# A change to a kernel

A Trainium2 kernel in raw Bass. Each change is traced through the code before it is run; then its result is given, and at the end why.

## The inputs

From the reference program:

~~~python
D_MODEL = 1024
BATCH = 1
SEQ = 256
DEPTH = 2
HEAD_DIM = 64
QBLOCK = 128
A_HEADS = 8
A_KV = 2
A_WINDOW = 128
B_HEADS = 8
B_KV = 2
CMP_BLOCK = 32
CMP_STRIDE = 16
CMP_HIDDEN = 128
SEL_BLOCK = 64
SEL_TOPN = 16
B_WINDOW = 512
SEL_QCHUNK = 16
C_HEADS = 8
BRANCH_WIDTH = 512
N_BRANCH = 3
REL_BUCKETS = 32
REL_MAX_DIST = 128
D_FF = 2816
FFN_RES = 0.5
N_SUB = 3
EPS = 1e-6
IN_WIDTH = (A_HEADS + 2 * A_KV) * HEAD_DIM + (B_HEADS + 6 * B_KV) * HEAD_DIM + 3 * B_HEADS + 3 * C_HEADS * HEAD_DIM + N_BRANCH * D_MODEL
kernel_name = "hybrid_gated_swa_nsa_stickbreak_macaron"
_drawn_inputs = setup_inputs
def setup_inputs(seed: int = 0) -> dict:
    key = jax.random.key(seed)
    ks = jax.random.split(key, 20)
    f32 = jnp.float32
    def nrm(k, shape, scale):
        return jax.random.normal(k, shape, f32) * scale
    D = D_MODEL
    return {
        "x": nrm(ks[0], (BATCH, SEQ, D), 1.0),
        "c": nrm(ks[1], (BATCH, D), 1.0),
        "rel_bias": nrm(ks[2], (REL_BUCKETS, A_HEADS + B_HEADS), 0.5),
        "ada_w": nrm(ks[3], (DEPTH, D, N_SUB * 3 * D), 0.5 * D ** -0.5),
        "ada_b": nrm(ks[4], (DEPTH, N_SUB * 3 * D), 0.02),
        "ln_pre": 1.0 + nrm(ks[5], (DEPTH, N_SUB, D), 0.02),
        "ln_post": 1.0 + nrm(ks[6], (DEPTH, N_SUB, D), 0.02),
        "ffn_w_gate": nrm(ks[7], (DEPTH, 2, D, D_FF), D ** -0.5),
        "ffn_w_up": nrm(ks[8], (DEPTH, 2, D, D_FF), D ** -0.5),
        "ffn_w_down": nrm(ks[9], (DEPTH, 2, D_FF, D), D_FF ** -0.5),
        "w_in": nrm(ks[10], (DEPTH, D, IN_WIDTH), D ** -0.5),
        "attn_sinks": nrm(ks[11], (DEPTH, A_HEADS), 1.0),
        "cmp_pos": nrm(ks[12], (DEPTH, 2, CMP_BLOCK, HEAD_DIM), 0.1),
        "cmp_w1": nrm(ks[13], (DEPTH, 2, CMP_BLOCK * HEAD_DIM, CMP_HIDDEN), (CMP_BLOCK * HEAD_DIM) ** -0.5),
        "cmp_w2": nrm(ks[14], (DEPTH, 2, CMP_HIDDEN, HEAD_DIM), CMP_HIDDEN ** -0.5),
        "w_branch": nrm(ks[15], (DEPTH, N_BRANCH, BRANCH_WIDTH, D), BRANCH_WIDTH ** -0.5),
        "w_out": nrm(ks[16], (DEPTH, D, D), D ** -0.5),
    }
def setup_inputs(seed=0):
    import zlib
    import numpy as np
    out = dict(_drawn_inputs(seed))
    spreads = {}
    factors = {'ln_pre': 4.462, 'ln_post': 5.434, 'attn_sinks': 5.002, 'cmp_pos': 4.661}
    for name, (base, spread) in spreads.items():
        noise = np.random.default_rng([zlib.crc32(name.encode()), seed]).standard_normal(out[name].shape)
        drawn = base * np.exp(spread * noise) if base else spread * noise
        out[name] = __import__('jax').numpy.asarray(drawn.astype(out[name].dtype))
    for name, factor in factors.items():
        out[name] = (out[name] * factor).astype(out[name].dtype)
    return out
~~~

## The kernel

This version passes the check below. Parts that the changes do not touch are left out, as marked.

~~~python
from contextlib import ExitStack
import concourse.bass as bass
from concourse import mybir
F32 = mybir.dt.float32
F32R = mybir.dt.float32r
ACT = mybir.ActivationFunctionType
ALU = mybir.AluOpType
AX = mybir.AxisListType
P = 128
D = 1024
S = 256
DEPTH = 2
DH = 64
HEADS = 8
HPG = 4
FF = 2816
NSUB = 3
# ... lines 18 to 23 left out
KC = D // P
# ... lines 25 to 28 left out
FB = 256
FSTEPS = FF // FB
# ... lines 31 to 43 stand in the diff
NJ = len(JOBS)
def job_slots(step):
    if 3 <= step <= 6:
        first = 2 * (step - 3)
    elif 9 <= step <= 16:
        first = HEADS + 2 * (step - 9)
# ... lines 50 to 59 left out
def trunk_program(nc, A, out):
    ctx = ExitStack()
    with ctx:
        def sb(name, shape, dt=F32):
            return ctx.enter_context(nc.sbuf_tensor(name, shape, dt))
        def sem(name):
            return ctx.enter_context(nc.semaphore(name))
# ... lines 67 to 74 left out
        g_raw = sb("g_raw", [P, KC, 24])
        g_hi = sb("g_hi", [P, KC, 24], F32R)
        g_lo = sb("g_lo", [P, KC, 24], F32R)
        bias = sb("bias", [P, 2 * HEADS, 2 * P])
# ... lines 79 to 85 stand in the diff
        cmp_01 = sb("cmp_01", [P, TOK, NCMP])
        ln_t = sb("ln_t", [P, 2, DEPTH * NSUB * KC])
        adab_t = sb("adab_t", [P, DEPTH * NSUB * 24])
        pos_t = sb("pos_t", [DH, DEPTH, 2 * CMP_BLOCK])
# ... lines 90 to 99 stand in the diff
        hid = sb("hid", [P, 2, 2, NCMP])
        hid_v = sb("hid_v", [P, 2, 4, 32])
# ... lines 102 to 111 left out
        def region(at, *shape, parts=P):
            n = 1
            for d_ in shape:
                n *= d_
            v = arena[0:parts, at:at + n]
            if len(shape) == 2:
                return v.rearrange("p (a b) -> p a b", b=shape[1])
            if len(shape) == 3:
                return v.rearrange("p (a b c) -> p a b c", b=shape[1], c=shape[2])
            return v
        ada_acc = region(0, 2 * MOD)
        ada_raw = region(2 * MOD, 4, D)
        ffn_a = region(12288, TOK, FB)
        ffn_s = region(12800, TOK, FB)
# ... lines 126 to 131 stand in the diff
        junk = region(11264, D)
        o_ = 4096
        aq = region(o_, 4, S); o_ += 1024
        ak = region(o_, 2, S); o_ += 512
        bq = region(o_, 4, S); o_ += 1024
        bks = region(o_, 2, S); o_ += 512
# ... lines 138 to 151 left out
        ps = ctx.enter_context(nc.psum_tensor("ps", [P, 8, 512], F32))
        GU, TB, MODB = 4, 6, 7
# ... lines 154 to 159 left out
        setup_in = [sem(f"setup_in{i}") for i in range(4)]
# ... lines 161 to 164 left out
        unit_used = sem("unit_used")
        ada_full = [sem(f"ada_full{i}") for i in range(4)]
# ... lines 167 to 174 stand in the diff
        mod_ready = sem("mod_ready")
        gt_ps = sem("gt_ps")
        gt_ready = sem("gt_ready")
# ... lines 178 to 204 left out
        hid_ps = sem("hid_ps")
# ... lines 206 to 214 left out
        sc_done = sem("sc_done")
# ... lines 216 to 230 left out
        m_ps = sem("m_ps")
        mhi_ready = sem("mhi_ready")
        mlo_ready = sem("mlo_ready")
        act_own = sem("act_own")
        dve_own = sem("dve_own")
        setup_pe = sem("setup_pe")
        setup_dve = sem("setup_dve")
        scratch_out = sem("scratch_out")
        out_sem = sem("out_sem")
        def branch_in(i, c, ts=slice(0, S)):
# ... lines 241 to 244 left out
        class Own:
            def __init__(self, eng, s):
                self.eng, self.s, self.n, self.base = eng, s, 0, 0
            def end(self):
                assert self.n < OWN
                self.eng.sem_inc(self.s, OWN - self.n)
            def done(self, ins):
                ins.then_inc(self.s, 1)
                self.n += 1
                self.eng.wait_ge(self.s, self.base + self.n)
        block = ctx.enter_context(nc.Block())
        def used(l, k):
            return l * LAYER_UNITS + k + RING + 1
# ... lines 258 to 264 stand in the diff
            return arena[:, at:at + 4 * w].rearrange("p (c n) -> p c n", n=w)
        def ada_before(l, f, j):
            return (l * 2 + f) * KC * ADA_STEPS + (j - 1) * KC
        def unit_parts(k, l, j):
# ... lines 269 to 271 left out
            if 0 <= q < FFN_UNITS:
                kind, j = j
                if kind == "D":
                    rows = A["ffn_w_down"][l, f, bass.ds(j * FB, FB), :].rearrange("(c p) n -> p c n", p=P)
# ... lines 276 to 283 left out
            if v_ < QKV_UNITS:
                col = 256 * v_ if v_ < 8 else GATE_COL + 24 + 256 * (v_ - 8)
                v = r.rearrange("p (c n) -> p c n", n=256)
                src = A["w_in"][l, :, col:col + 256].rearrange("(c p) n -> p c n", p=P)
                return [(v[:, 4 * i:4 * i + 4], src[:, 4 * i:4 * i + 4]) for i in range(2)]
            v_ -= QKV_UNITS
            if v_ < 18:
                i, half, part = v_ // 6, v_ // 3 % 2, v_ % 3
                v = r.rearrange("p (c n) -> p c n", n=512)
                if part < 2:
                    c0 = MERGE_COL + i * D + half * 512
                    src = A["w_in"][l, part * 512:part * 512 + 512, c0:c0 + 512]
                else:
                    src = A["w_branch"][l, i, :, half * 512:half * 512 + 512]
                src = src.rearrange("(c p) n -> p c n", p=P)
                return [(v[:, 2 * e:2 * e + 2], src[:, 2 * e:2 * e + 2]) for e in range(2)]
            v_ -= 18
            rows = A["w_out"][l, v_ * 256:v_ * 256 + 256, :].rearrange("(c p) n -> p c n", p=P)
# ... lines 302 to 304 left out
        def _(sp):
# ... lines 306 to 319 left out
            sp.dma_start(arena[0:48, 12544:12544 + P],
                         A["ln_post"].rearrange("l s (c p) -> (l s c) p", p=P)).then_inc(setup_in[0], 16)
            sp.dma_start(arena[0:72, 12672:12672 + 2 * P].rearrange("r (l p) -> r l p", p=P),
                         A["ada_b"].rearrange("l (r p) -> r l p", p=P)).then_inc(setup_in[0], 16)
            sp.dma_start(arena[0:DH, 12928:12928 + 2 * DH].rearrange("r (l d) -> r l d", d=DH),
                         A["cmp_pos"].rearrange("l k j d -> (k j) l d")).then_inc(setup_in[0], 16)
            sp.dma_start(w_raw[:, 0, 1536:1536 + P], A["k_flip"]).then_inc(flip_in, 16)
# ... lines 327 to 333 left out
            for i in range(2):
                sp.dma_start(w_raw[:, 1 + i, :].rearrange("p (h n) -> p h n", n=256),
                             bass.AP(tensor=sc.tensor, offset=i * 8 * 384, ap=[[1, P], [384, 8], [1, 256]])).then_inc(setup_in[2], 16)
            sp.dma_start(x[:, :, :], A["x"][0].rearrange("(t p) d -> p t d", p=P)).then_inc(x_in, 16)
            for n in range(8, 16):
                first_modulation(n)
            for dst, src in ((neg_tri, "k_negtri"), (causal01, "k_causal01"), (causal_neg, "k_causalneg")):
                sp.dma_start(dst[:, :], A[src]).then_inc(const_in, 16)
            sp.dma_start(cmp_neg[:, :, :], A["k_cmpneg"]).then_inc(const_in, 16)
            sp.dma_start(cmp_01[:, :, :], A["k_cmp01"]).then_inc(const_in, 16)
            sp.dma_start(sink[:, :, :].rearrange("p l h -> p (l h)"),
                         A["attn_sinks"].rearrange("l h -> (l h)").unsqueeze(0).to_broadcast([P, DEPTH * HEADS])).then_inc(const_in, 16)
            sp.wait_ge(setup_pe, 12)
            def load(l, k, j=None):
                sp.wait_ge(lo_ready, unit_of(l, k) + 1)
                for dst, src in unit_parts(k, l, j):
                    sp.dma_start(dst, src).then_inc(raw_full[k % RING], 16)
            def ffn(l, f):
# ... lines 352 to 387 stand in the diff
                                cs = slice(8 * half, 8 * half + 8)
                                sp.dma_start(w1[:, e, cs], rows[:, cs]).then_inc(w1_in, 16)
                        for e in range(2):
                            sp.dma_start(w2k[:, e, :], A["cmp_w2"][l, 0]).then_inc(w1_in, 16)
# ... lines 392 to 404 stand in the diff
            pool.memset(cmp_p[:, :, :], 0.0).then_inc(setup_in[3], 1)
            for n in range(16, 24):
                pool.wait_ge(ada_done, n - 3)
                k = n % KC
                pool.dma_start(ada_raw[:, n % 4, :], A["ada_w"][0, k * P:k * P + P, 2 * D:3 * D]).then_inc(ada_gate[n % 4], 16)
        @block.scalar
        def _(act):
            own = Own(act, act_own)
# ... lines 413 to 423 left out
            def split_h(l, s):
                for q in range(4):
                    act.wait_ge(h32_ready, (l * NSUB + s) * 4 + q + 1)
                    act.activation(h_hi[:, 2 * q:2 * q + 2, :], hbuf[:, 2 * q:2 * q + 2, :], ACT.Copy).then_inc(hhi_ready, 1)
            def rms_of_y(l, s):
                own.done(act.activation(jst[:, 0, 11:12], eps_t[:, 0:1], ACT.Sqrt))
                for t in range(TOK):
                    if t == 0:
                        act.wait_ge(y_half, l * NSUB + s + 1)
# ... lines 433 to 438 left out
            def ffn(l, f):
                k0 = f * (FFN_UNITS + MIX_UNITS)
                def step(j, end, units):
                    n = (l * 2 + f) * FSTEPS
                    for t in range(TOK):
                        if t == 0:
                            act.wait_ge(gu_done, n + j + 1)
                        else:
                            act.wait_ge(unit_used, used(l, k0) + end)
                        act.activation(ffn_s[:, t, :], ps[:, GU + t, 0:FB], ACT.Silu).then_inc(silu_done, 1)
                    units(0)
                    units(1)
                    act.wait_ge(at_ps, n + j + 1)
                    act.activation(act_hi[:, 0, 0:2, :], ps[:, TB, :].rearrange("p (a b) -> p a b", b=S),
                                   ACT.Copy).then_inc(ahi_ready, 1)
                    units(2)
# ... lines 455 to 462 left out
                def next_units(i):
# ... lines 464 to 523 left out
            with act.Fori(0, DEPTH) as l:
# ... lines 525 to 588 left out
                rms_of_y(l, 2)
                own.end()
        @block.vector
        def _(dve):
            own = Own(dve, dve_own)
            def lo_parts(l, k):
                u = unit_of(l, k)
# ... lines 596 to 623 stand in the diff
                    own.done(dve.reciprocal(stat[:, t:t + 1], stat[:, 2 + t:3 + t]))
                    dve.tensor_scalar(out=xs[:, t, :], in0=x[:, t, :], scalar1=stat[:, t:t + 1], scalar2=None,
                                      op0=ALU.mult).then_inc(xs_ready, 1)
            def norm_h(l, s):
                for q in range(4):
                    dve.wait_ge(h_ps, (l * NSUB + s) * 4 + q + 1)
                    for c in (2 * q, 2 * q + 1):
                        ins = dve.tensor_scalar(out=hbuf[:, c, :], in0=ps[:, HB[q], (c % 2) * S:(c % 2) * S + S],
                                                scalar1=mod_a[:, s, c:c + 1], scalar2=modc[:, s, c:c + 1],
                                                op0=ALU.mult, op1=ALU.add)
# ... lines 634 to 637 left out
            def low_h(l, s, q):
                dve.wait_ge(hhi_ready, (l * NSUB + s) * 4 + q + 1)
                dve.tensor_tensor(h_lo[:, 2 * q:2 * q + 2, :], hbuf[:, 2 * q:2 * q + 2, :],
                                  h_hi[:, 2 * q:2 * q + 2, :].bitcast(F32), ALU.subtract).then_inc(hlo_ready, 1)
            def gate_copy(l, s):
                dve.wait_ge(g_ps, l * NSUB + s + 1)
                own.done(dve.tensor_copy(gate_sb, ps[:, GU:GU + 2, :]))
            def residual(l, s):
                for t in range(TOK):
                    dve.wait_ge(yrms_done, (l * NSUB + s) * 2 + t + 1)
# ... lines 648 to 651 left out
                    dve.tensor_tensor(x[:, t, :], x[:, t, :], xs[:, t, :], ALU.add).then_inc(x_done, 1)
            def ffn(l, f):
                k0 = f * (FFN_UNITS + MIX_UNITS)
                def step(j, units, sums=lambda pair: None):
                    n = (l * 2 + f) * FSTEPS
                    for t in range(TOK):
                        dve.wait_ge(silu_done, n * 2 + j * 2 + t + 1)
                        dve.tensor_tensor(ffn_a[:, t, :], ffn_s[:, t, :], ps[:, GU + t, FB:2 * FB], ALU.mult).then_inc(act_done, 1)
                    sums(0)
                    units(0)
                    sums(1)
                    units(1)
                    dve.wait_ge(ahi_ready, n + j + 1)
                    dve.tensor_tensor(act_lo[:, 0, 0:2, :], ps[:, TB, :].rearrange("p (a b) -> p a b", b=S),
                                      act_hi[:, 0, 0:2, :].bitcast(F32), ALU.subtract).then_inc(alo_ready, 1)
                    sums(2)
# ... lines 668 to 673 stand in the diff
                        dve.wait_ge(hi_ready, unit_of(l, k) + j * 3 + 1)
                        dve.tensor_tensor(w_lo[:, k % RING, :], w_raw[:, k % RING, :], w_hi[:, k % RING, :].bitcast(F32),
                                          ALU.subtract).then_inc(lo_ready, 1)
                    def sums(pair):
                        if ada and f == 0:
# ... lines 679 to 683 left out
                def ada_sum(j, pair):
                    w = ada_width(f)
                    acc = ada_acc[:, bass.ds((j - 1) * w, w)]
                    half = pair // 2
                    src = ada_view(f, half)
                    if pair % 2 == 0:
                        dve.wait_ge(ada_half[half], ((l * 2 + f) * ADA_STEPS + j) * 16)
                    for c in (2 * (pair % 2), 2 * (pair % 2) + 1):
# ... lines 692 to 694 left out
                        else:
                            dve.wait_ge(ada_sums, ada_before(l, f, j) + k + SUMS_AHEAD)
                            ins = dve.scalar_tensor_tensor(out=acc, in0=src[:, c], scalar=c_act[:, k:k + 1], in1=acc,
                                                           op0=ALU.mult, op1=ALU.add)
                        ins.then_inc(ada_sums, 1)
                with dve.Fori(1, ADA_STEPS + 1) as j:
                    loop_step(j, True)
                with dve.Fori(ADA_STEPS + 1, FSTEPS - 1) as j:
                    loop_step(j, False)
                def next_units(i):
                    if f == 0:
                        lo_parts(l, k0 + FFN_UNITS + i)
# ... lines 707 to 713 stand in the diff
                    return
                b = n % 2
                st = jst[:, b, :]
                row = bias[:, h if kind == "a" else HEADS + h, :]
                dve.wait_ge(sc_done, l * NJ + n + 1)
                dve.tensor_tensor(job_s[:, b, 0:P], ps[:, SB + b, 0:P], row[:, P:2 * P], ALU.add)
                dve_read = dve.tensor_tensor(job_s[:, b, P:3 * P], ps[:, SB + b, P:3 * P], row, ALU.add)
                dve_read.then_inc(s_read, 1)
                dve.wait_ge(s_read, l * NJ + n + 1)
                dve.tensor_reduce(st[:, 0:1], job_s[:, b, 0:P], axis=AX.X, op=ALU.max)
                own.done(dve.tensor_reduce(st[:, 1:2], job_s[:, b, P:3 * P], axis=AX.X, op=ALU.max))
                if kind == "a":
                    dve.tensor_scalar(out=st[:, 2:4], in0=st[:, 0:2], scalar1=sink[:, bass.ds(l, 1), h], scalar2=-1.0,
                                      op0=ALU.max, op1=ALU.mult).then_inc(s_ready, 1)
                else:
                    dve.tensor_scalar(out=st[:, 2:4], in0=st[:, 0:2], scalar1=-1.0, scalar2=None,
                                      op0=ALU.mult).then_inc(s_ready, 1)
            def middle(l, n):
# ... lines 732 to 734 left out
                dve.wait_ge(front_done, l * NJ + n + 1)
                if kind == "c":
                    if n >= 26:
                        dve.wait_ge(mid_done, l * NJ + n - 1)
# ... lines 739 to 741 left out
                    dve.wait_ge(s_read, l * NJ + n + 1)
                    dve.tensor_tensor(job_p[:, b, :], job_p[:, b, :], causal01[:, :], ALU.mult).then_inc(p_ready, 1)
# ... lines 744 to 747 left out
                if kind != "a":
                    c0 = HEADS * (1 if kind == "slc" else 2) + h
# ... lines 750 to 781 left out
            dve.wait_ge(setup_in[1], 32)
# ... lines 783 to 786 left out
            dve.wait_ge(setup_in[3], 6)
            def first_sum(n):
# ... lines 789 to 794 left out
                if n:
                    dve.wait_ge(ada_done, n)
# ... lines 797 to 801 left out
                ins.then_inc(ada_done, 1)
# ... lines 803 to 811 left out
                first_sum(n)
            dve.wait_ge(x_in, 16)
            dve.wait_ge(const_in, 6 * 16)
            for k in range(RING):
                lo_parts(0, k)
# ... lines 817 to 840 stand in the diff
                        bank = ps[:, QB + v % 2, :]
                        if v == 5:
# ... lines 843 to 853 left out
                    if v == 5:
                        dve.wait_ge(q_out_dve, l * 4 + 2)
                        for e in range(2):
                            for half in range(2):
                                for g in range(2):
                                    a0 = kvin[:, e, g, :]
                                    src = bass.AP(tensor=a0.tensor, offset=a0.offset + half,
# ... lines 861 to 880 left out
                    if v == 8:
# ... lines 882 to 893 left out
                        dve.tensor_tensor(cp, cp, cst[:, 0, :].unsqueeze(2).to_broadcast([P, 16, NCMP]), ALU.subtract).then_inc(cs_ready, 1)
# ... lines 895 to 909 left out
                        dve.tensor_tensor(cp, cp, cst[:, 2, :].unsqueeze(2).to_broadcast([P, 16, NCMP]), ALU.mult).then_inc(cp_ready, 1)
                    if 14 <= v < 32 and (v - 14) % 3 == 2:
                        it = (v - 14) // 3
                        i, half = it // 2, it % 2
                        for t in range(TOK):
# ... lines 915 to 920 left out
                            if i == 0:
                                dve.tensor_tensor(m, mg[:, t, :], branch_out(it, t), ALU.mult).then_inc(br_read, 1)
                            else:
                                dve.tensor_tensor(mg[:, t, :], mg[:, t, :], branch_out(it, t), ALU.mult).then_inc(dve_own, 1)
                                own.n += 1
# ... lines 926 to 931 stand in the diff
                            lo, hi = ((act_lo[:, 1, 2 * q:2 * q + 2, :], act_hi[:, 1, 2 * q:2 * q + 2, :]) if v == 30 else
# ... lines 933 to 939 stand in the diff
                scale_x(l, 2)
                norm_h(l, 2)
                ffn(l, 1)
                gate_copy(l, 2)
# ... lines 944 to 946 left out
        def _(pe):
# ... lines 948 to 951 left out
                return pe.matmul(out_, ll, rh, start=False, stop=last, skip_group_check=True)
            def w_part(k, width):
# ... lines 954 to 967 stand in the diff
                    for q in range(4):
                        for c in (2 * q, 2 * q + 1):
                            ins = pe.transpose(ps[:, HB[q], (c % 2) * S + t * P:(c % 2) * S + t * P + P],
                                               xs[:, t, c * P:c * P + P], ident[:, :])
                        if t == TOK - 1:
                            ins.then_inc(h_ps, 1)
            def wait_h(l, s, c):
# ... lines 975 to 984 stand in the diff
                n = (l * 2 + f) * FSTEPS
# ... lines 986 to 1024 left out
                gate_up(k0, 0, 0, 0, first=True)
                gate_up(k0 + 1, 1, 0, 0)
# ... lines 1027 to 1033 stand in the diff
                    gate_up(k0, 1, j, j)
# ... lines 1035 to 1047 stand in the diff
                po = DH * (h % 2)
                g = h // HPG
# ... lines 1050 to 1053 left out
                if n >= 2:
                    pe.wait_ge(s_read, l * NJ + n - 1)
                S_ = ps[:, SB + b, :]
                if kind == "c":
                    q, k = cq[hs, h // 2, :], ck[hs, h // 2, :]
                    pe.matmul(S_[:, 0:S], k[:, 0:P], q, start=True, stop=True)
                    pe.matmul(S_[:, S:S + P], k[:, P:2 * P], q[:, P:2 * P], start=True, stop=True).then_inc(sc_done, 1)
# ... lines 1061 to 1064 left out
                pe.matmul(S_[:, P:3 * P], q[:, P:2 * P], k, start=True, stop=True).then_inc(sc_done, 1)
            def middle(l, n):
# ... lines 1067 to 1070 left out
                pe.wait_ge(p_ready, l * NJ + n + 1)
                if n >= 1:
                    if JOBS[n - 1][0] == "c":
                        pe.wait_ge(mask_done, l * HEADS + n - 24)
                    else:
                        pe.wait_ge(pt_ready, l * NJ + n)
# ... lines 1077 to 1090 left out
            def values(l, n):
# ... lines 1092 to 1096 left out
                done = {"a": 0, "slc": 4, "win": 4, "c": 8}[kind] + h // 2
# ... lines 1098 to 1125 left out
            pe.wait_ge(setup_in[3], 5)
            pe.transpose(ps[:, 0, 0:KC], arena[0:KC, 12288:12288 + P], ident[0:KC, 0:KC]).then_inc(setup_pe, 1)
# ... lines 1128 to 1132 left out
            pe.wait_ge(setup_in[0], 64)
            for i in range(2):
                pe.transpose(ps[:, 1, 64 * i:64 * i + 48], arena[0:48, 12416 + P * i:12416 + P * i + P], ident[0:48, 0:48]).then_inc(setup_pe, 1)
            for i in range(2):
                pe.transpose(ps[:, 1, 128 + P * i:128 + P * i + 72], arena[0:72, 12672 + P * i:12672 + P * i + P], ident[0:72, 0:72]).then_inc(setup_pe, 1)
            for i in range(2):
                pe.transpose(ps[0:DH, 1, 384 + DH * i:384 + DH * i + DH], arena[0:DH, 12928 + DH * i:12928 + DH * i + DH],
                             ident[0:DH, 0:DH]).then_inc(setup_pe, 1)
            pe.wait_ge(flip_in, 16)
            pe.wait_ge(setup_in[2], 32)
# ... lines 1143 to 1148 left out
                ins.then_inc(setup_pe, 1)
            pe.wait_ge(setup_act, 4)
# ... lines 1151 to 1172 stand in the diff
                    if v < QKV_UNITS:
                        if v >= 2:
# ... lines 1175 to 1249 left out
                    if v == 6:
# ... lines 1251 to 1256 left out
                        ins.then_inc(hid_ps, 1)
# ... lines 1258 to 1283 left out
                    if v == 9:
                        pe.wait_ge(cp_ready, l + 1)
                        for i in range(4):
                            ins = pe.transpose(ps[:, MB + 1, i * P:i * P + P],
# ... lines 1288 to 1293 stand in the diff
                            for c in (2 * q, 2 * q + 1):
                                for t in range(TOK):
                                    ch = c + (4 if v == 32 else 0)
                                    ins = pe.transpose(ps[:, MID + q, (c % 2) * S + t * P:(c % 2) * S + t * P + P],
                                                       merged[:, t, ch * P:ch * P + P], ident[:, :])
# ... lines 1299 to 1306 left out
    before = (p[:, None] < p[None, :]).astype(np.float32)
# ... lines 1308 to 1325 left out
def kernel(x, c, rel_bias, ada_w, ada_b, ln_pre, ln_post, ffn_w_gate, ffn_w_up, ffn_w_down,
# ... lines 1327 to 1335 left out
    arrays, A = {}, {}
    for name, a in {**given, **constants()}.items():
        a = np.ascontiguousarray(a)
        arrays["in_" + name] = a
        A[name] = nc.dram_tensor("in_" + name, a.shape, mybir.dt.from_np(a.dtype), kind="ExternalInput").ap()
    A["scratch"] = nc.dram_tensor("bias_scratch", (2, 8, 384), F32, kind="Internal").ap()
# ... lines 1342 to 1344 left out
~~~

## The check

Each version is built for the chip and then run in the instruction-level simulator with its race detector on. The run must end, and the outputs must be finite and agree with the reference within bounds. A version can fail by a data race, a semaphore race, a deadlock, NaN or inf, wrong values, a read of memory that it has not written, or a refusal by the build. The simulator fills memory that was never written with NaN and refuses most reads of bytes that still belong to an earlier tile.

## Change 1, to the kernel above

~~~diff
--- before.py
+++ after.py
@@ -31,13 +31,15 @@
 FFN_UNITS = 3 * FSTEPS
 SUMS_AHEAD = 8
 ADA_STEPS = 8
+ADA_COLS = (4 * D, 3 * D)
+MIX_ADA_LOAD = {15: 0, 20: 1, 21: 2, 25: 3, 26: 4, 27: 5, 28: 6, 29: 7}
+MIX_ADA_SUM = {18: 0, 20: 1, 21: 2, 22: 3, 23: 4, 24: 5, 25: 6, 27: 7}
 QKV_UNITS = 14
 MIX_UNITS = QKV_UNITS + 3 * 6 + 4
 LAYER_UNITS = 2 * FFN_UNITS + MIX_UNITS
 GATE_COL = 2048
 MERGE_COL = 3608
 MOD = 3 * D
-HALF = MOD // 2
 JOBS = ([("a", h) for h in range(HEADS)]
         + [(k, h) for h in range(HEADS) for k in ("slc", "win")]
         + [("c", h) for h in range(HEADS)])
@@ -79,7 +81,6 @@
         ident = sb("ident", [P, P])
         neg_tri = sb("neg_tri", [P, P])
         neg_ones = sb("neg_ones", [P, P])
-        ones = sb("ones", [P, 1])
         causal01 = sb("causal01", [P, 3 * P])
         causal_neg = sb("causal_neg", [P, 3 * P])
         cmp_neg = sb("cmp_neg", [P, TOK, NCMP])
@@ -90,10 +91,12 @@
         c_act = sb("c_act", [P, KC])
         sink = sb("sink", [P, DEPTH, HEADS])
         eps_t = sb("eps_t", [P, 1])
-        modc = sb("modc", [P, NSUB, 24])
+        modc = sb("modc", [P, NSUB, 2 * KC])
         mod_a = sb("mod_a", [P, NSUB, KC])
         mod_g = sb("mod_g", [P, NSUB, KC])
-        gt = sb("gt", [KC, NSUB, P])
+        gt = sb("gt", [KC, 2, P])
+        rows = sb("rows", [32, P])
+        sel = sb("sel", [P, 63])
         stat = sb("stat", [P, 16])
         w2k = sb("w2k", [P, 2, DH])
         w2v = sb("w2v", [P, DH])
@@ -126,6 +129,8 @@
         SCR = AR - 2048
         xs = region(SCR, TOK, D)
         gate_sb = region(12288, 2, 512)
+        mix_acc = region(1024, 2 * D)
+        mix_raw = [region(3072, 2 * D), region(5632, 2 * D)]
         w1 = region(0, 2, 16, P)
         mg = region(0, TOK, 512)
         hbuf = region(10240, KC, S)
@@ -167,8 +172,11 @@
         ada_half = [sem(f"ada_half{i}") for i in range(2)]
         ada_sums = sem("ada_sums")
         ada_done = sem("ada_done")
-        modps_done = sem("modps_done")
-        modc_ready = sem("modc_ready")
+        rows_ps = sem("rows_ps")
+        rows_ready = sem("rows_ready")
+        cols_ps = sem("cols_ps")
+        mix_ada = [sem(f"mix_ada{i}") for i in range(2)]
+        mix_sums = sem("mix_sums")
         ada_gate = [sem(f"ada_gate{i}") for i in range(4)]
         setup_act = sem("setup_act")
         y_half = sem("y_half")
@@ -258,7 +266,7 @@
         def unit_of(l, k):
             return l * LAYER_UNITS + k
         def ada_width(f):
-            return (2 if f == 0 else 1) * MOD // ADA_STEPS
+            return ADA_COLS[f] // ADA_STEPS
         def ada_view(f, half):
             w = ada_width(f)
             at = 2 * MOD + half * 4 * w
@@ -352,36 +360,40 @@
                 k0 = f * (FFN_UNITS + MIX_UNITS)
                 load(l, k0, ("GA", 0))
                 load(l, k0 + 1, ("GB", 0))
-                def step(j, ada):
+                def step(j, ada_1=None, ada_0=None):
                     for i, kind in enumerate(("GA", "GB", "D")):
                         sp.wait_ge(lo_ready, unit_of(l, k0 + i) + j * 3)
                         for dst, src in unit_parts(k0 + 2 + i, l, (kind, j - 1 if kind == "D" else j)):
                             sp.dma_start(dst, src).then_inc(raw_full[(k0 + 2 + i) % RING], 16)
-                        if i < 2 and ada:
-                            if f == 0:
-                                ada_load(j - 1, i)
-                            else:
-                                with sp.If(l < DEPTH - 1):
-                                    ada_load(j - 1, i)
+                        if i == ada_1:
+                            ada_load(j - 2, 1)
+                        if i == ada_0:
+                            ada_load(j - 1, 0)
                 def ada_load(j, half):
+                    if f == 0:
+                        ada_half_load(j, half)
+                    else:
+                        with sp.If(l < DEPTH - 1):
+                            ada_half_load(j, half)
+                def ada_half_load(j, half):
                     w = ada_width(f)
                     lw, col = (l, MOD) if f == 0 else ((l + 1) % DEPTH, 0)
                     sp.wait_ge(ada_sums, ada_before(l, f, j) + 4 * half - 4 + SUMS_AHEAD)
                     sp.dma_start(ada_view(f, half),
                                  A["ada_w"][lw, 4 * P * half:4 * P * half + 4 * P, bass.ds(col + (j - 1) * w, w)]
                                  .rearrange("(c p) n -> p c n", p=P)).then_inc(ada_half[half], 16)
-                step(1, False)
+                step(1)
                 sp.wait_ge(ada_done, 24)
-                with sp.Fori(2, ADA_STEPS + 2) as j:
-                    step(j, True)
-                with sp.Fori(ADA_STEPS + 2, FSTEPS) as j:
-                    step(j, False)
+                step(2, ada_0=2)
+                with sp.Fori(3, ADA_STEPS + 2) as j:
+                    step(j, ada_1=0, ada_0=2)
+                step(ADA_STEPS + 2, ada_1=0)
                 load(l, k0 + FFN_UNITS - 1, ("D", FSTEPS - 1))
             with sp.Fori(0, DEPTH) as l:
                 ffn(l, 0)
                 for v in range(MIX_UNITS):
                     if v == 3:
-                        sp.wait_ge(modps_done, l * 6 + 6)
+                        sp.wait_ge(rows_ps, l * 4 + 3)
                         for e in range(2):
                             rows = A["cmp_w1"][l, e].rearrange("(c p) h -> p c h", p=P)
                             for half in range(2):
@@ -392,13 +404,23 @@
                         sp.dma_start(w2v[:, :], A["cmp_w2"][l, 1]).then_inc(w1_in, 16)
                         sp.dma_start(g_raw[:, :, :], A["w_in"][l, :, GATE_COL:GATE_COL + 24].rearrange("(c p) n -> p c n", p=P)).then_inc(bg_in, 16)
                     load(l, FFN_UNITS + v)
+                    if v in MIX_ADA_LOAD:
+                        k = MIX_ADA_LOAD[v]
+                        if k >= 2:
+                            sp.wait_ge(mix_sums, l * KC + k - 1)
+                        else:
+                            sp.wait_ge(hid_ps, l + 1)
+                            sp.wait_ge(sc_done, l * NJ + (8, 24)[k])
+                        sp.dma_start(mix_raw[k % 2], A["ada_w"][l, k * P:k * P + P, 2 * MOD + D:3 * MOD]).then_inc(mix_ada[k % 2], 16)
                 ffn(l, 1)
             sp.wait_ge(x_done, DEPTH * NSUB * TOK + TOK)
             sp.dma_start(out[0].rearrange("(t p) d -> p t d", p=P), x[:, :, :]).then_inc(out_sem, 16)
             sp.wait_ge(out_sem, 16)
         @block.gpsimd
         def _(pool):
-            pool.memset(ones[:, :], 1.0).then_inc(setup_in[3], 1)
+            pool.memset(sel[:, 0:31], 0.0)
+            pool.memset(sel[:, 32:63], 0.0)
+            pool.memset(sel[:, 31:32], 1.0).then_inc(setup_in[3], 1)
             pool.memset(neg_ones[:, :], -1.0).then_inc(setup_in[3], 1)
             pool.memset(eps_t[:, :], EPS).then_inc(setup_in[3], 1)
             pool.memset(hid_v[:, :, :, :], 0.0).then_inc(setup_in[3], 1)
@@ -596,28 +618,28 @@
                 dve.wait_ge(hi_ready, u + 1)
                 dve.tensor_tensor(w_lo[:, k % RING, :], w_raw[:, k % RING, :], w_hi[:, k % RING, :].bitcast(F32),
                                   ALU.subtract).then_inc(lo_ready, 1)
-            def modulate(l, s, n, lw=None):
-                lw = l if lw is None else lw
-                dve.wait_ge(modps_done, 2 * n - 1)
-                c0 = (lw * NSUB + s) * 24
-                ins = dve.tensor_tensor(modc[:, s, 0:16], ps[:, MODB, s * 32:s * 32 + 16], adab_t[:, bass.ds(c0, 16)], ALU.add)
-                ins.then_inc(modc_ready, 1)
-                dve.wait_ge(modc_ready, n)
-                g0 = (lw * NSUB + s) * KC
+            def rows_out(n, r):
+                dve.wait_ge(rows_ps, n)
+                dve.tensor_copy(rows[0:r, :], ps[0:r, MODB, 0:P]).then_inc(rows_ready, 1)
+            def shift(l, s, at):
+                c0 = (l * NSUB + s) * 24
+                return dve.tensor_tensor(modc[:, s, 0:KC], ps[:, MODB, 256 + at:256 + at + KC], adab_t[:, bass.ds(c0, KC)], ALU.add)
+            def gain(l, s, at):
+                c0 = (l * NSUB + s) * 24 + KC
+                g0 = (l * NSUB + s) * KC
+                own.done(dve.tensor_tensor(modc[:, s, KC:2 * KC], ps[:, MODB, 256 + at:256 + at + KC], adab_t[:, bass.ds(c0, KC)], ALU.add))
                 own.done(dve.scalar_tensor_tensor(out=mod_a[:, s, :], in0=modc[:, s, KC:2 * KC], scalar=1.0,
                                                   in1=ln_t[:, 0, bass.ds(g0, KC)], op0=ALU.add, op1=ALU.mult))
-            def modulate_gate(l, s, n, lw=None):
-                lw = l if lw is None else lw
-                dve.wait_ge(modps_done, 2 * n)
-                c0 = (lw * NSUB + s) * 24 + 16
-                own.done(dve.tensor_tensor(modc[:, s, 16:24], ps[:, MODB, s * 32 + 16:s * 32 + 24], adab_t[:, bass.ds(c0, 8)], ALU.add))
-                g0 = (lw * NSUB + s) * KC
-                dve.scalar_tensor_tensor(out=mod_g[:, s, :], in0=modc[:, s, 16:24],
+            def gate(l, s, at):
+                c0 = (l * NSUB + s) * 24 + 2 * KC
+                g0 = (l * NSUB + s) * KC
+                own.done(dve.tensor_tensor(modc[:, s, KC:2 * KC], ps[:, MODB, 256 + at:256 + at + KC], adab_t[:, bass.ds(c0, KC)], ALU.add))
+                dve.scalar_tensor_tensor(out=mod_g[:, s, :], in0=modc[:, s, KC:2 * KC],
                                          scalar=1.0 if s == 1 else 0.5,
                                          in1=ln_t[:, 1, bass.ds(g0, KC)], op0=ALU.mult, op1=ALU.mult).then_inc(mod_ready, 1)
             def gate_turned(s, n):
                 dve.wait_ge(gt_ps, n)
-                dve.tensor_copy(gt[:, s, :], ps[0:KC, MODB, 128:256]).then_inc(gt_ready, 1)
+                dve.tensor_copy(gt[:, s % 2, :], ps[0:KC, MODB, 384:512]).then_inc(gt_ready, 1)
             def scale_x(l, s):
                 for t in range(TOK):
                     dve.wait_ge(xrms_done, (l * NSUB + s) * 2 + t + 1)
@@ -668,6 +690,11 @@
                     units(2)
                     sums(3)
                 step(0, lambda i: lo_parts(l, k0 + 3 + i))
+                if f == 0:
+                    rows_out(l * 4 + 2, KC)
+                    dve.wait_ge(cols_ps, l * 4 + 2)
+                    gate(l, 0, 0)
+                    gate_turned(0, l * 3 + 1)
                 def loop_step(j, ada):
                     def units(i):
                         k = k0 + 3 + i
@@ -707,7 +734,26 @@
                     else:
                         with dve.If(l < DEPTH - 1):
                             lo_parts(l, LAYER_UNITS + i)
-                step(FSTEPS - 1, next_units)
+                def modulation(i):
+                    if f == 0:
+                        if i == 1:
+                            rows_out(l * 4 + 3, 32)
+                        if i == 3:
+                            dve.wait_ge(cols_ps, l * 4 + 3)
+                            own.done(shift(l, 1, 0))
+                            own.done(shift(l, 2, 3 * KC))
+                            gain(l, 1, KC)
+                            gate(l, 1, 2 * KC)
+                            gate_copy(l, 0)
+                    elif i in (1, 3):
+                        with dve.If(l < DEPTH - 1):
+                            if i == 1:
+                                rows_out(l * 4 + 5, 16)
+                            else:
+                                dve.wait_ge(cols_ps, l * 4 + 5)
+                                own.done(shift((l + 1) % DEPTH, 0, 0))
+                                gain((l + 1) % DEPTH, 0, KC)
+                step(FSTEPS - 1, next_units, modulation)
             def front(l, n):
                 kind, h = JOBS[n]
                 if kind == "c":
@@ -817,24 +863,20 @@
             with dve.Fori(0, DEPTH) as l:
                 own.n, own.base = 0, l * OWN
                 scale_x(l, 0)
-                modulate(l, 0, l * 3 + 1)
+                with dve.If(l < 1):
+                    rows_out(1, 16)
+                    dve.wait_ge(cols_ps, 1)
+                    own.done(shift(0, 0, 0))
+                    gain(0, 0, KC)
                 norm_h(l, 0)
                 with dve.If(l < 1):
                     for n in range(16, 24):
                         first_sum(n)
-                modulate_gate(l, 0, l * 3 + 1)
-                gate_turned(0, l * 3 + 1)
                 ffn(l, 0)
-                modulate(l, 2, l * 3 + 2)
-                modulate_gate(l, 2, l * 3 + 2)
-                gate_copy(l, 0)
-                gate_turned(2, l * 3 + 2)
+                gate_turned(1, l * 3 + 2)
                 residual(l, 0)
                 scale_x(l, 1)
-                modulate(l, 1, l * 3 + 3)
                 norm_h(l, 1)
-                modulate_gate(l, 1, l * 3 + 3)
-                gate_turned(1, l * 3 + 3)
                 for v in range(MIX_UNITS):
                     if v in (2, 5, 6, 7):
                         dve.wait_ge(unit_used, used(l, FFN_UNITS + v))
@@ -926,6 +968,8 @@
                                 dve.wait_ge(dve_own, own.base + own.n)
                                 dve.tensor_tensor(m, m, mg[:, t, :], ALU.add).then_inc(br_read, 1)
                     jobs(l, v)
+                    if v == 30:
+                        gate_turned(2, l * 3 + 3)
                     if v in (30, 32):
                         for q in range(2):
                             dve.wait_ge(mhi_ready, l * 4 + (v - 30) + q + 1)
@@ -933,7 +977,23 @@
                                       (h_lo[:, 4 + 2 * q:6 + 2 * q, :], h_hi[:, 4 + 2 * q:6 + 2 * q, :]))
                             dve.tensor_tensor(lo, ps[:, MID + q, :].rearrange("p (a b) -> p a b", b=S),
                                               hi.bitcast(F32), ALU.subtract).then_inc(mlo_ready, 1)
+                    if v == 29:
+                        dve.wait_ge(cols_ps, l * 4 + 4)
+                        gain(l, 2, 0)
+                        gate(l, 2, KC)
                     lo_parts(l, FFN_UNITS + v + 3)
+                    if v in MIX_ADA_SUM:
+                        k = MIX_ADA_SUM[v]
+                        dve.wait_ge(mix_ada[k % 2], l * 64 + 16 * (k // 2) + 16)
+                        if k == 0:
+                            ins = dve.tensor_scalar(out=mix_acc, in0=mix_raw[0], scalar1=c_act[:, 0:1], scalar2=None, op0=ALU.mult)
+                        else:
+                            dve.wait_ge(mix_sums, l * KC + k)
+                            ins = dve.scalar_tensor_tensor(out=mix_acc, in0=mix_raw[k % 2], scalar=c_act[:, k:k + 1], in1=mix_acc,
+                                                           op0=ALU.mult, op1=ALU.add)
+                        ins.then_inc(mix_sums, 1)
+                    if v == 28:
+                        rows_out(l * 4 + 4, 16)
                     if v == 34:
                         gate_copy(l, 1)
                 residual(l, 1)
@@ -954,14 +1014,17 @@
                 s = k % RING
                 return (w_hi[:, s, :].rearrange("p (c n) -> p c n", n=width),
                         w_lo[:, s, :].rearrange("p (c n) -> p c n", n=width))
-            def columns(s, n0, src, c0, c1):
-                for c in range(c0, c1):
-                    ins = pe.matmul(ps[:, MODB, s * 32 + c:s * 32 + c + 1], src[:, n0 + c * P:n0 + c * P + P], ones[:, 0:1],
-                                    start=True, stop=True)
-                ins.then_inc(modps_done, 1)
+            def sum_rows(src, n):
+                for i in range(n):
+                    ins = pe.matmul(ps[0:n, MODB, 0:P], sel[:, 31 - i:31 - i + n], src[:, i * P:i * P + P],
+                                    start=i == 0, stop=i == n - 1)
+                ins.then_inc(rows_ps, 1)
+            def turn_rows(n, r):
+                pe.wait_ge(rows_ready, n)
+                pe.transpose(ps[:, MODB, 256:256 + r], rows[0:r, :], ident[0:r, 0:r]).then_inc(cols_ps, 1)
             def gate_row(s, n):
                 pe.wait_ge(mod_ready, n)
-                pe.transpose(ps[0:KC, MODB, 128:256], mod_g[:, s, :], ident[:, :]).then_inc(gt_ps, 1)
+                pe.transpose(ps[0:KC, MODB, 384:512], mod_g[:, s, :], ident[:, :]).then_inc(gt_ps, 1)
             def h_columns(l, s):
                 for t in range(TOK):
                     pe.wait_ge(xs_ready, (l * NSUB + s) * 2 + t + 1)
@@ -975,10 +1038,10 @@
                 if c % 2 == 0:
                     pe.wait_ge(hlo_ready, (l * NSUB + s) * 4 + c // 2 + 1)
             def gate_rows_out(l, s):
-                pe.wait_ge(gt_ready, l * NSUB + (1, 3, 2)[s])
+                pe.wait_ge(gt_ready, l * NSUB + s + 1)
                 for c in range(KC):
                     ins = pe.matmul(ps[:, GU + c // 4, (c % 4) * P:(c % 4) * P + P],
-                                    ident[0:KC, c:c + 1].to_broadcast([KC, P]), gt[:, s, :], start=True, stop=True)
+                                    ident[0:KC, c:c + 1].to_broadcast([KC, P]), gt[:, s % 2, :], start=True, stop=True)
                 ins.then_inc(g_ps, 1)
             def ffn(l, f):
                 k0 = f * (FFN_UNITS + MIX_UNITS)
@@ -1027,7 +1090,13 @@
                 gate_up(k0 + 2, 0, 1, 0)
                 turn(0)
                 gate_up(k0 + 3, 1, 1, 0)
+                if f == 0:
+                    pe.wait_ge(ada_done, 24)
+                    sum_rows(ada_acc[:, 2 * D:3 * D], KC)
                 down(k0 + 4, 0, 0, True, False)
+                if f == 0:
+                    turn_rows(l * 4 + 2, KC)
+                    gate_row(0, l * 3 + 1)
                 with pe.Fori(2, FSTEPS) as j:
                     gate_up(k0 - 1, 0, j, j)
                     turn(j - 1)
@@ -1035,13 +1104,21 @@
                     down(k0 + 1, j - 1, j, False, False)
                 if f == 0:
                     pe.wait_ge(ada_sums, ada_before(l, 1, 1) + SUMS_AHEAD)
-                    columns(2, MOD, ada_acc, 0, 16)
-                    columns(2, MOD, ada_acc, 16, 24)
+                    sum_rows(ada_acc, 32)
+                else:
+                    with pe.If(l < DEPTH - 1):
+                        pe.wait_ge(ada_sums, ada_before(l + 1, 0, 1) + SUMS_AHEAD)
+                        sum_rows(ada_acc, 16)
                 turn(FSTEPS - 1)
                 gate_rows_out(l, 2 * f)
+                if f == 0:
+                    turn_rows(l * 4 + 3, 32)
+                else:
+                    with pe.If(l < DEPTH - 1):
+                        turn_rows(l * 4 + 5, 16)
                 down(k0 + FFN_UNITS - 1, FSTEPS - 1, 0, False, True)
                 if f == 0:
-                    gate_row(2, l * 3 + 2)
+                    gate_row(1, l * 3 + 2)
             def front(l, n):
                 kind, h = JOBS[n]
                 b = n % 2
@@ -1151,22 +1228,12 @@
             pe.wait_ge(setup_dve, 4)
             pe.wait_ge(ada_done, 16)
             pe.wait_ge(const_in, 6 * 16)
+            sum_rows(ada_acc, 16)
+            turn_rows(1, 16)
             with pe.Fori(0, DEPTH) as l:
-                pe.wait_ge(ada_sums, ada_before(l, 0, 1) + SUMS_AHEAD)
-                columns(0, 0, ada_acc, 0, 16)
                 h_columns(l, 0)
-                pe.wait_ge(modc_ready, l * 3 + 1)
-                with pe.If(l < 1):
-                    pe.wait_ge(ada_done, 24)
-                columns(0, 0, ada_acc, 16, 24)
-                gate_row(0, l * 3 + 1)
                 ffn(l, 0)
-                pe.wait_ge(gt_ready, l * NSUB + 2)
-                columns(1, 0, ada_acc, 0, 16)
                 h_columns(l, 1)
-                pe.wait_ge(modc_ready, l * 3 + 3)
-                columns(1, 0, ada_acc, 16, 24)
-                gate_row(1, l * 3 + 3)
                 for v in range(MIX_UNITS):
                     k = FFN_UNITS + v
                     pe.wait_ge(lo_ready, unit_of(l, k) + RING + 1)
@@ -1288,6 +1355,14 @@
                                                cmp_p[:, 4 * i:4 * i + 4, :].rearrange("p a b -> p (a b)"), ident[:, :])
                         ins.then_inc(cpt_ps, 1)
                     jobs(l, v)
+                    if v == 28:
+                        pe.wait_ge(mix_sums, l * KC + KC)
+                        sum_rows(mix_acc, 16)
+                    if v == 29:
+                        turn_rows(l * 4 + 4, 16)
+                    if v == 30:
+                        gate_row(2, l * 3 + 3)
+                        pe.wait_ge(gt_ready, l * 3 + 3)
                     if v in (30, 32):
                         pe.wait_ge(br_read, l * 12 + 10 + v - 30)
                         for q in range(2):
~~~

### Trace

1. The hunks in order.
- Constants: ADA_COLS (4096, 3072), two MIX_ADA tables; HALF goes.
- Buffers: `ones` out; `rows` [32,P] and `sel` [P,63] in; `modc` loses a third; `gt` drops to two slots.
- Arena: `mix_acc` 1024..3072, `mix_raw` 3072..5120 and 5632..7680.
- Semaphores: `rows_ps`, `rows_ready`, `cols_ps`, `mix_ada`, `mix_sums` replace `modps_done`, `modc_ready`.
- SP: half-loads of ada_w shifted over the steps; mix loads added; w1 waits on `rows_ps`.
- Pool: `sel` memsets.
- DVE: `rows_out`, `shift`, `gain`, `gate`; modulation placed inside `ffn`, under `If` at the layer start and the f=1 tail, and in mix steps 18..30.
- PE: `sum_rows`, `turn_rows`, `gate_row` on bank MODB=7, at matching places.

2. Is the sum arithmetic right? `sel[:, 31 - i:31 - i + n]` puts the one at column i, so row i of `ps[0:n, MODB, 0:P]` receives the column sum of chunk i. `start=i == 0` opens the group and later matmuls add zeros to the other rows. n is 8, 16 or 32, so a single quadrant is written. The PSUM rule in the Trainium skill, that `first_mm` clears bits over the bank for the quadrants written and keeps the data, fits, since nothing else accumulates in that group. f=0 covers columns MOD..MOD+4D: rows 0-7 shift 1, 8-15 gain 1, 16-23 gate 1, 24-31 shift 2. `shift(l, 2, 3 * KC)` takes rows 24-31. The mix columns `2 * MOD + D:3 * MOD` supply gain 2 and gate 2. The layout agrees.

3. Do the row counters line up? Sums: 1 at setup; layer 0 gives 2 (KC), 3 (32), 4 (mix), 5 (f=1, under `l < DEPTH - 1`); layer 1 gives 6, 7, 8. DVE waits for l*4+2, l*4+3, l*4+4, l*4+5: 2, 3, 4, 5 and then 6, 7, 8. `turn_rows` uses the same numbers. `mod_ready`, `gt_ps` and `gt_ready` run 1, 2, 3 per layer in the order s=0, 1, 2, which the new `l * NSUB + s + 1` matches.

4. Can the gt slots collide? Slot 0 serves s=0 and s=2. `gate_turned(2, ...)` at v==30 overwrites it; the earlier reader `gate_rows_out(l, 0)` raised `g_ps`, and DVE waited for that in `gate_copy(l, 0)`. The line that closes it is `dve.wait_ge(g_ps, l * NSUB + s + 1)`.

5. Does the early `gate_copy(l, 0)` inside `modulation(3)` overwrite live data? `gate_sb` is 12288..13312, the same floats as `ffn_a` and `ffn_s`. It follows the wait on `ahi_ready` for the last step, which ACT raises after `at_ps`, so the transposes have read `ffn_a`; the same chain covers DVE's own reads of `ffn_s`, whose `act_done` PE awaits before those transposes. The order holds.

6. Do the mix loads overwrite live regions? mix_raw[0] covers the end of w1 (0..4096) and aq. SP waits `hid_ps` l+1 and `sc_done` l*NJ+8, that is, eight A score jobs. mix_raw[1] covers bq, bks and 7168..7680; it waits for `sc_done` +24. What occupies 7168..7680 is left out. Counts: k=2 at load v=21 waits `mix_sums` 1, made at DVE v=18; k=3 waits 2, made at v=20; k=7 at v=29 waits 6, made at v=25. DVE v=27 needs that k=7 load, which SP issues after load 29, long needed only up to unit v=30. `mix_ada` parity waits are 16..64 per layer. No cycle appears here. Which banks the other work around v=28 uses is left out.

7. Does the f=0 tail lock? PE runs sum_rows(32), turn(10), gate_rows_out, then waits `rows_ready` l*4+3. DVE makes that in `sums(1)`, after `units(0)`, which needs only a slot PE already released. The last `down` follows, and `units(2)` needs it, after rows_out. No cycle.

8. Are the conditional blocks neutral for counters outside them? `Own.done` does three things when the program is traced: `ins.then_inc(self.s, 1)`, `self.n += 1`, and `wait_ge(self.s, self.base + self.n)`. The Python count grows whether or not the block runs on the chip. The layer loop is `dve.Fori(0, DEPTH)`, traced once with `own.base = l * OWN`. The new first block is `with dve.If(l < 1):` holding `own.done(shift(0, 0, 0))` and `gain(0, 0, KC)`, which calls `own.done` twice. That is three counts inside an `If`. The removed `modulate(l, 0, ...)` had its `own.done` outside any `If`, and the old `If` held only `first_sum`, which increments `ada_done`.

9. Layer 0: the block runs, all three increments occur, and the f=1 tail block (`own.done(shift(...))` and `gain`, another three) runs too because l < 1. `own.end` adds OWN - n, so `dve_own` reaches OWN exactly.

10. Layer 1: base is OWN. `scale_x` makes its a increments and its waits pass at OWN + a. The `If(l < 1)` is skipped, so nothing is added. The next `own.done` the printed lines show is in `gate(l, 0, 0)` after `step(0)` of `ffn(l, 0)`: its instruction brings `dve_own` to OWN + a + 1, while the wait was traced as OWN + a + 4. Is there a compensating increment? `dve_own` is raised in `Own.done`, in `Own.end` and in the merge line that also does `own.n += 1`; the hunk has no `Else`, and the lines from `scale_x` to `norm_h` are printed. DVE is the only raiser and is stopped at its own wait, so it never returns. PE then waits for `mod_ready` 4 in `gate_row(0, l * 3 + 1)`, and SP and ACT follow.

11. Remaining places. `rows` in the SP function and `unit_parts` is local, so the buffer name stays intact in DVE and PE. `sel` is written before PE's setup wait. SBUF growth is small.

12. Weighing: the hang is certain on every schedule once layer 1 starts. Left-out bank assignments could hide an earlier fault in layer 0, but no printed line shows one. The run is forecast to stop with DVE waiting on `dve_own`.

Verdict before the run: it deadlocks (chance of passing: 3 in 100).

### Result

The version deadlocked.

~~~text
DeadlockException: Deadlock detected!
simulate(): machine quiescent with 8 timeline(s) still parked — deadlock:
  Core 0: DVE waits for an instruction of its own.
  The program has branches, so an instruction said to be still to come may never run.
  Core 0: DVE is stuck at I-7894 (FusedRegOps, just before kernel.py:637): dve_own (Sem195) is 515 and must be >= 518. DVE I-2475 (Reciprocal, kernel.py:646) adds 1 on each pass of its loop, and DVE is stuck in that loop at I-7894; 124 more instructions would add to it.
  Core 0: PL is stuck at I-7708 (EventSemaphore, just after kernel.py:431): barrier_Pool_Activation_PE_DVE_SP_gather (Sem96) is 0 and must be >= 4. SP I-7705 (Drain, just after kernel.py:417) would add 1, but comes 349 instructions after I-7726, where SP is stuck; 3 more instructions would add to it.
  Core 0: PE is stuck at I-4799 (Matmult, kernel.py:1027): mod_ready (Sem135) is 3 and must be >= 4. DVE I-2618 (TensorScalarPtr, kernel.py:637) adds 1 on each pass of its loop, and DVE is stuck in that loop at I-7894; 2 more instructions would add to it.
  Core 0: SP is stuck at I-7726 (FusedRegOps, just before kernel.py:367): lo_ready (Sem113) is 111 and must be >= 112. DVE I-2586 (TensorTensor, kernel.py:619) adds 1 on each pass of its loop, and DVE is stuck in that loop at I-7894; 59 more instructions would add to it.
  Core 0: ACT is stuck at I-1368 (Activation, kernel.py:474): at_ps (Sem152) is 23 and m
~~~

## Trying a fix

Steps 8 to 10 found it: DVE's wait for `dve_own` >= 518 at 515 counts the three skipped `If(l < 1)` increments, and PE's `mod_ready` wait follows. The f=1 tail, skipped before `gate_copy(l, 2)`, repeats the slip. Both blocks need a counter untouched by skipping.

~~~diff
--- before.py
+++ after.py
@@ -242,4 +242,5 @@
         act_own = sem("act_own")
         dve_own = sem("dve_own")
+        dve_once = sem("dve_once")
         setup_pe = sem("setup_pe")
         setup_dve = sem("setup_dve")
@@ -614,4 +615,5 @@
         def _(dve):
             own = Own(dve, dve_own)
+            once = Own(dve, dve_once)
             def lo_parts(l, k):
                 u = unit_of(l, k)
@@ -625,5 +627,5 @@
                 c0 = (l * NSUB + s) * 24
                 return dve.tensor_tensor(modc[:, s, 0:KC], ps[:, MODB, 256 + at:256 + at + KC], adab_t[:, bass.ds(c0, KC)], ALU.add)
-            def gain(l, s, at):
+            def gain(l, s, at, own=own):
                 c0 = (l * NSUB + s) * 24 + KC
                 g0 = (l * NSUB + s) * KC
@@ -752,6 +754,6 @@
                             else:
                                 dve.wait_ge(cols_ps, l * 4 + 5)
-                                own.done(shift((l + 1) % DEPTH, 0, 0))
-                                gain((l + 1) % DEPTH, 0, KC)
+                                once.done(shift((l + 1) % DEPTH, 0, 0))
+                                gain((l + 1) % DEPTH, 0, KC, once)
                 step(FSTEPS - 1, next_units, modulation)
             def front(l, n):
@@ -867,6 +869,6 @@
                     rows_out(1, 16)
                     dve.wait_ge(cols_ps, 1)
-                    own.done(shift(0, 0, 0))
-                    gain(0, 0, KC)
+                    once.done(shift(0, 0, 0))
+                    gain(0, 0, KC, once)
                 norm_h(l, 0)
                 with dve.If(l < 1):
~~~

With DEPTH = 2 each block runs once, in layer 0, in traced order, so `dve_once` counts 1 to 3 and then 4 to 6. `dve_own` then holds only unconditional increments, and both layers match their traced counts. One semaphore is added. Layer 1 has not run to its end before, so a wrong value or a race in its left-out lines could still show; the printed counters for rows, columns and gates line up. Chance of passing: 85 in 100.

The patched version passed the check.

The pass confirms that conditional counts kept on `dve_once` free layer 1, and that no second fault stops the check; the patched version was not run on a chip. The patch cures the fault and gives up nothing of the change. Its base stays 0, which fits DEPTH = 2: with more layers the tail would run again, and its waits for 4 to 6 would already be met. The two moved blocks were not tested apart.

## Why change 1 failed

The count `n` in DVE's wait values is fixed when the loop body is traced once, for both layers; only the base follows `l`. So where a block is skipped ahead of a wait that counts its increments, those increments have to be made good, for example by an `Else` or by a counter of their own whose waits fit the passes that run the block. Before the change the calls in `modulate` stood outside any `If`, which kept the traced count and the chip's count equal.

A run on the chip would be expected to hang too: by the code the count is never supplied, and the Trainium skill's page on debugging hangs names unsatisfiable semaphore waits as a cause.

The trace in hindsight. The forecast was right, by the true cause. Step 10 decided it: its OWN + a + 1 against OWN + a + 4 is 515 against 518, with a = 2. Its PE wait on `mod_ready` 4 is printed too.

Step 6 is false in "waits 6, made at v=25": `mix_sums` reaches 6 with k=5, which `MIX_ADA_SUM` puts at v=24; v=25 sums k=6 and makes 7. Its conclusion stands.

Step 9 is right for layer 0, but the trace leaves out layer 1's skipped tail, which adds three more missing counts: unpatched, the wait in `gate_copy(l, 2)` would be six too high, three from each skipped block. No run reached that wait unpatched; the patched version moves those counts to `dve_once` as well.

Step 6 leaves 7168..7680 and the banks open. The failing run did not settle them; the patched version passed the check with both as they were.

To carry over. When counted increments with trace-time wait values are placed inside an `If` in a loop traced once, recount the semaphore for the iteration that skips the block, at each later wait that counts those increments.
